# A change to a kernel

A Trainium2 kernel in raw Bass. Each change is traced through the code before it is run; then its result is given, and at the end why.

## The inputs

From the reference program:

~~~python
D_MODEL = 1024
BATCH = 1
SEQ = 512
DEPTH = 2
DEC_BATCH = 8
DEC_SEQ = 1
PAST_LEN = 1024
PAGE_SIZE = 128
N_A_LAYERS = DEPTH // 2
N_B_LAYERS = DEPTH - N_A_LAYERS
A_HEADS = 8
A_DK = D_MODEL // A_HEADS
A_DV = D_MODEL // A_HEADS
CONV_W = 4
CHUNK = 64
A_QKV = 2 * A_HEADS * A_DK + A_HEADS * A_DV
A_IN = A_QKV + A_HEADS * A_DV + 2 * A_HEADS
B_HEADS = 16
B_KV_HEADS = 4
B_HD = D_MODEL // B_HEADS
B_GROUP = B_HEADS // B_KV_HEADS
WINDOW = 128
BLOCK = 128
ROT_DIM = B_HD // 4
ROPE_THETA = 500000.0
D_FF = 2816
N_EXPERTS = 8
TOP_K = 2
D_FF_EXPERT = 1024
N_DENSE = (DEPTH + 1) // 2
N_MOE = DEPTH // 2
EPS = 1e-6
kernel_name = "yoco_gdn_swa_sink_moe_step"
~~~

The reference program's inputs, by name, type and shape:

~~~text
x_prompt: float32 [1, 512, 1024]
x_sample: float32 [8, 1, 1024]
state_conv: float32 [1, 8, 3, 3072]
state_delta: float32 [1, 8, 8, 128, 128]
cache_k_win: float32 [8, 128, 4, 64]
cache_v_win: float32 [8, 128, 4, 64]
a_norm: float32 [1, 1024]
a_w_in: float32 [1, 1024, 4112]
a_conv_w: float32 [1, 4, 3072]
a_A_log: float32 [1, 8]
a_dt_bias: float32 [1, 8]
a_o_norm: float32 [1, 128]
a_w_out: float32 [1, 1024, 1024]
kv_norm: float32 [1024]
w_kv: float32 [1024, 512]
k_norm: float32 [64]
b_norm: float32 [1, 1024]
b_w_q: float32 [1, 1024, 1024]
b_q_norm: float32 [1, 64]
b_sinks: float32 [1, 16]
b_w_o: float32 [1, 1024, 1024]
ffn_norm: float32 [2, 1024]
dense_w_gu: float32 [1, 1024, 5632]
dense_w_down: float32 [1, 2816, 1024]
moe_router: float32 [1, 1024, 8]
moe_router_b: float32 [1, 8]
moe_w_gu: float32 [1, 8, 1024, 2048]
moe_w_down: float32 [1, 8, 1024, 1024]
~~~

## The kernel

This version passes the check below. Parts that the changes do not touch are left out, as marked.

~~~python
from contextlib import ExitStack
import numpy as np
import concourse.bass as bass
from concourse import mybir
F32 = mybir.dt.float32
F32R = mybir.dt.float32r
I32 = mybir.dt.int32
ALU = mybir.AluOpType
ACT = mybir.ActivationFunctionType
AX = mybir.AxisListType.X
ds = bass.ds
D = 1024
# ... lines 13 to 16 left out
AH, DK = 8, 128
NQKV = 3 * AH
C = 128
# ... lines 20 to 127 left out
    c.P = ctx.enter_context(nc.psum_tensor("P", [128, 8, 512], F32))
# ... lines 129 to 138 left out
def load_chunk(c, sp, number, s, src, wait=True):
# ... lines 140 to 160 left out
def three_products(nc, out, w_hi, w_lo, x_hi, x_lo, first, last):
    for n, (w, x) in enumerate(((w_hi, x_hi), (w_hi, x_lo), (w_lo, x_hi))):
        for b in range(2):
            ins = nc.tensor.matmul(out[:, b], w, x[:, b * HALF:(b + 1) * HALF],
                                   start=(first and n == 0), stop=(last and n == 2))
# ... lines 166 to 179 left out
    def start(self, c, sp, wait=True):
# ... lines 181 to 520 left out
        ins = three_products(nc, out, w_hi[:, k], w_lo[:, k], c.x_hi[:, k], c.x_lo[:, k], k == 0, k == KT - 1)
    return ins
LEVELS = (2, 4, 8, 16, 32)
HL = AH // 2
class Lane:
    def __init__(self, c, name, steps):
        self.steps = steps
        self.sems = {who: c.sem(f"{name}_{who}") for who in steps}
        self.at = {who: 0 for who in steps}
    def done(self, ins, who, i, *steps):
        for step in steps:
            assert i * len(self.steps[who]) + self.steps[who].index(step) == self.at[who], (who, i, step)
            self.at[who] += 1
        return ins.then_inc(self.sems[who], len(steps))
    def after(self, eng, i, **steps):
        if 0 <= i < NCH:
            for who, step in steps.items():
                eng.wait_ge(self.sems[who], i * len(self.steps[who]) + self.steps[who].index(step) + 1)
def delta_phase(nc, c, io, L, sp_next, early, split):
    by_level = lambda *names: [f"{name}{s}" for s in LEVELS for name in names]
# ... lines 541 to 548 stand in the diff
                 "pool": ["E1"] + by_level("E")}),
        ("chain", {"pe": ["KS", "U", "S_add", "out", "o_back"],
                   "act": ["sq_o", "root_o"],
                   "dve": ["VS", "v", "v2", "S", "t", "r_o", "ON", "x"],
                   "pool": ["S_dec"]})))
    sem = lambda s: c.sem(f"delta_{s}")
    own, cleared, levelled, stored, last_added = (sem(s) for s in ("own", "cleared", "levelled", "stored", "last_added"))
    edge_turned, edge_read, edge_stored = (sem(f"edge_{s}") for s in ("turned", "read", "stored"))
    (s_loaded, s_decays, s_faded, s_cleared, s_gathered, s_padded, s_turned, s_read, s_masked, s_squared, s_rooted, s_scaled,
     s_scored, s_given, s_outer, s_updated, s_stored) = (c.sem(f"sample_{s}") for s in
        ("loaded", "decays", "faded", "cleared", "gathered", "padded", "turned", "read", "masked", "squared", "rooted", "scaled",
         "scored", "given", "outer", "updated", "stored"))
    L.s_stored, L.stored = s_stored, stored
    gates_pe, gates_dve = sem("gates_pe"), sem("gates_dve")
    ident, ones = cols(c, CI), cols(c, CONE)
    both = (0, 1)
    bank = lambda g, b: c.P[:, 4 * g + b].rearrange("p (h x) -> p h x", h=HL)
    half = lambda g, b, i: c.P[:, 4 * g + b, 256 * i:256 * i + 256].rearrange("p (h x) -> p h x", h=HL)
    heads = lambda g: slice(HL * g, HL * g + HL)
    tokens = lambda part, g, n: L.qkv[:, part * AH + HL * g:part * AH + HL * g + HL, n * C:(n + 1) * C]
    G = lambda g, n: L.G_tok[:, n, heads(g)]
    beta = lambda g, n: L.b_tok[:, n, heads(g)]
    big = lambda name, g, n=0: L.delta[g][name][n % len(L.delta[g][name])]
    small = lambda name, g, n: L.small[g][:, n % 2, L.small_at[name]:L.small_at[name] + HL]
# ... lines 573 to 575 left out
    def per_head(ap, width=C):
        return ap.unsqueeze(2).broadcast_to([ap.shape[0], HL, width])
    def for_heads(ap):
        return ap.unsqueeze(1).broadcast_to([ap.shape[0], HL, ap.shape[1]])
    upper, lower = slice(0, 64), slice(64, 128)
    eye = cols(c, CHALFEYE, 64)
    S = L.s_state
# ... lines 583 to 597 left out
    with nc.Block() as block:
# ... lines 599 to 617 left out
        @block.gpsimd
        def _(pool):
            low = pool.to_reg(NEG)
            nc.gpsimd.memset(s_tok[:], 0.0).then_inc(s_cleared, 1)
            pool.wait_ge(gates_pe, 2)
            for g in both:
                nc.gpsimd.memset(big("F", g), 0.0).then_inc(cleared, 1)
            def mask(g, n):
                prep[g].after(pool, n, dve="diff")
                prep[g].done(nc.gpsimd.affine_select(out=big("AT", g, n), in_=big("AT", g, n), compare_op=ALU.is_ge, fill=low, base=0,
                                                     pattern=[[0, HL], [1, C]], channel_multiplier=-1), "pool", n, "mask")
            def squares(g, n):
                prep[g].after(pool, n - 1, pe="ssq")
                prep[g].done(nc.gpsimd.tensor_tensor(big("SQ", g), tokens(0, g, n), tokens(0, g, n), ALU.mult), "pool", n, "sq_q")
            def scale(g, n):
                prep[g].after(pool, n, dve="c")
                LTc = big("LTc", g)
# ... lines 635 to 648 stand in the diff
                    pool.wait_ge(levelled, 16)
                    inv[g].after(pool, n - 1, pe="Y16")
                elif s == 2:
                    inv[g].after(pool, n - 1, pe="Y32")
                elif s == 4:
                    inv[g].after(pool, n, pe="E1", dve="W1")
                else:
                    inv[g].after(pool, n, pe=f"Y{s // 4}")
                inv[g].done(nc.gpsimd.tensor_tensor(E(g, s), big("LTc", g), for_heads(L.levels[:, s.bit_length() - 1]), ALU.mult),
                            "pool", n, f"E{s}")
            def decay_state(g, n):
                if n == 0:
                    chain[g].done(nc.gpsimd.memset(big("S", g, 1), 0.0), "pool", n, "S_dec")
                else:
                    prep[g].after(pool, n, act="e_last")
                    chain[g].after(pool, n - 1, dve="S", pe="out")
                    chain[g].done(nc.gpsimd.tensor_tensor(big("S", g, n + 1), big("S", g, n), per_head(small("e_last", g, n)), ALU.mult),
# ... lines 666 to 674 left out
                pool.wait_ge(s_scored, 1)
                pool.wait_ge(s_scaled, 4)
                nc.gpsimd.tensor_tensor(d_mask[:, k], prod[:, k].unsqueeze(1).broadcast_to([128, TS, 128]),
                                        cols(c, CPLACE, TS).unsqueeze(2).broadcast_to([128, TS, 128]), ALU.mult).then_inc(s_masked, 1)
            for step in (squares, mask):
                for g in both:
                    step(g, 0)
            for g in both:
                scale(g, 0)
                part(g, 0, 1)
            for g in both:
                part(g, 0, 2)
            for g in both:
                scale_corner(g, 0)
            for n in range(NCH):
                more, last = n + 1 < NCH, n == NCH - 1
                for s in LEVELS:
# ... lines 692 to 698 stand in the diff
                        for g in both:
                            mask(g, n + 1)
                    if s == 8:
                        for g in both:
                            decay_state(g, n)
                    if n == 0 and s == 16:
                        pool.wait_ge(edge_stored, 48)
                        for pad in pads:
                            nc.gpsimd.memset(pad, 0.0).then_inc(s_cleared, 1)
                    if n == 1:
                        fade_sample(LEVELS.index(s))
                    if n == 2 and s < 16:
                        fade_sample(5 + LEVELS.index(s))
                    if last and s in (2, 4):
                        mask_deltas(s // 4)
                if more:
                    for g in both:
                        scale(g, n + 1)
                        part(g, n + 1, 1)
                    for g in both:
# ... lines 719 to 726 stand in the diff
            def turn(to, of):
                for h in range(HL):
                    ins = pe.transpose(to[:, h], of[:, h], ident)
                return ins
            def full(to, lhs, rhs):
                for h in range(HL):
                    ins = pe.matmul(to[:, h], lhs[:, h], rhs[:, h], start=True, stop=True)
                return ins
            def blocks(to, lhs, rhs):
                for h in range(HL):
                    for rows in (upper, lower):
                        ins = pe.matmul(to[rows, h], lhs[rows, h], rhs[rows, h], start=True, stop=True)
                return ins
            def gates_turned():
                for n in range(NCH):
                    ins = pe.transpose(c.P[:, 0, n * 128:(n + 1) * 128], L.gate_rows[:, n * C:(n + 1) * C], ident)
                ins.then_inc(gates_pe, 1)
                pe.matmul(c.P[:, 1, 0:128], ones, L.gate_spread[:], start=True, stop=True).then_inc(gates_pe, 1)
            def gates_summed():
                pe.wait_ge(gates_dve, 2)
                pe.matmul(c.P[:, 2, 0:NCH * AH], cols(c, CU), L.g_tok[:].rearrange("p n h -> p (n h)"),
                          start=True, stop=True).then_inc(gates_pe, 1)
            def decay(g, n):
                prep[g].after(pe, n - 1, dve="bq")
                if n == 0:
                    pe.wait_ge(gates_dve, 4)
                for h in range(HL):
# ... lines 754 to 760 stand in the diff
                prep[g].done(full(bank(g, 3), tokens(1, g, n), tokens(1, g, n)), "pe", n, "kk")
            def query_scores(g, n):
                prep[g].after(pe, n, dve="LT")
                prep[g].done(full(bank(g, 3), tokens(1, g, n), tokens(0, g, n)), "pe", n, "qk")
            def values(g, n):
                prep[g].after(pe, n, dve="attn")
                prep[g].done(turn(bank(g, 3), tokens(2, g, n)), "pe", n, "v_tok")
            def query_sums(g, n):
                prep[g].after(pe, n, dve="VP", pool="sq_q")
                for h in range(HL):
                    ins = pe.matmul(c.P[:, 4 * g + 3, h:h + 1], big("SQ", g)[:, h], ones[:, 0:1], start=True, stop=True)
                prep[g].done(ins, "pe", n, "ssq")
            def first(g, n):
                inv[g].after(pe, n, pool="E1")
                inv[g].after(pe, n - 1, dve="XW32")
                if n == 0:
                    pe.wait_ge(edge_read, 6)
                for h in range(HL):
                    for rows in (upper, lower):
# ... lines 780 to 790 left out
            def join_one(g, n):
                inv[g].after(pe, n, dve="XW32")
                prep[g].after(pe, n, pool="LT12")
                for h in range(HL):
                    ins = pe.matmul(half(g, 0, 0)[lower, h], big("LT12", g, n)[upper, h], X(g)[upper, h], start=True, stop=True)
                inv[g].done(ins, "pe", n, "Y64")
            def join_two(g, n):
                inv[g].after(pe, n, act="Y64")
                for h in range(HL):
                    ins = pe.matmul(half(g, 0, 1)[upper, h], big("Y", g)[lower, h], W(g)[lower, h], start=True, stop=True)
                inv[g].done(ins, "pe", n, "W64")
            def recall(g, n):
                chain[g].after(pe, n - 1, dve="S")
                chain[g].after(pe, n - 1, dve="x")
                prep[g].after(pe, n, pool="k_dec")
                chain[g].done(full(bank(g, 2), tokens(1, g, n), big("S", g, n)), "pe", n, "KS")
            def solve(g, n):
                inv[g].after(pe, n, act="F12")
                prep[g].after(pe, n, dve="VP")
                if n:
                    chain[g].after(pe, n, dve="VS")
                else:
                    pe.wait_ge(s_given, 1)
                ins = full(bank(g, 2), big("F", g), big("VP", g, n))
                if n:
                    chain[g].done(ins, "pe", n, "U")
                else:
                    chain[g].done(ins, "pe", n, "KS", "U")
            def add_state(g, n):
                chain[g].after(pe, n, dve="v2")
                inv[g].after(pe, n + 1, act="Y2")
                ins = full(bank(g, 0), big("KS", g, n), big("WK", g))
                if n < NCH - 1:
                    chain[g].done(ins, "pe", n, "S_add")
                else:
# ... lines 826 to 839 stand in the diff
                    pe.matmul(bank(g, 1)[:, h], tokens(0, g, n)[:, h], big("S", g, n)[:, h], start=(h == 0), stop=False)
            def last_from_chunk(g, n):
                chain[g].after(pe, n, dve="v")
                for h in range(HL):
                    ins = pe.matmul(bank(g, 1)[:, h], big("AT", g, n)[:, h], big("VT", g)[:, h], start=False, stop=(h == HL - 1))
                chain[g].done(ins, "pe", n, "S_add", "out")
            def turn_back(g, n):
                chain[g].after(pe, n, dve="ON")
                chain[g].after(pe, n, dve="v2")
                chain[g].done(turn(bank(g, 2), big("VT", g)), "pe", n, "o_back")
            def edges(part):
                at = (4, 5, 6, 0, 1, 2)[part]
                for m in range(4):
                    ins = pe.transpose(c.P[0:11, at, m * 128:(m + 1) * 128], L.edge[:, part * 4 + m], ident)
                ins.then_inc(edge_turned, 1)
            def sample_rows():
                pe.wait_ge(s_gathered, 3)
# ... lines 857 to 866 left out
            def sample_scores():
                pe.wait_ge(s_padded, 2)
                pe.wait_ge(s_faded, AH)
                prep[0].after(pe, NCH - 1, dve="bq")
# ... lines 871 to 885 left out
            def sample_outer(q):
                k, gp, i = outers[q]
                if q == 0:
                    pe.wait_ge(s_masked, 2)
                    pe.wait_ge(s_given, 2)
                    pe.wait_ge(s_read, 4)
                    prep[1].after(pe, NCH - 1, dve="bq")
                else:
                    pe.wait_ge(s_updated, 2 * q)
                for j in range(2):
                    at = slice(32 * (2 * gp + j), 32 * (2 * gp + j) + 32)
                    ins = pe.matmul(c.P[:, 4 * j + 3].rearrange("p (r v) -> p r v", r=4), k_keep[at, k], d_mask[at, k, 4 * i:4 * i + 4],
                                    start=True, stop=True)
                ins.then_inc(s_outer, 1)
# ... lines 900 to 903 left out
            for g in both:
                decay(g, 0)
            for part in range(3, 6):
                edges(part)
            for step in (keys, key_scores, query_scores, first):
                for g in both:
                    step(g, 0)
            for n in range(NCH):
                more, last = n + 1 < NCH, n == NCH - 1
                for s in LEVELS:
                    for g in both:
                        level_one(g, n, s)
                    if s == 2 and n:
                        for g in both:
                            add_state(g, n - 1)
                        for g in both:
                            if more:
                                decay(g, n + 1)
                    if s == 2 and not n:
                        for g in both:
                            values(g, 0)
                    if s == 4 and n:
                        give_out(1, n - 1)
                    if more and s == 8:
                        for g in both:
                            keys(g, n + 1)
                    if more and s == 16:
                        for g in both:
                            key_scores(g, n + 1)
                    if last and s == 8:
                        sample_back()
                    if last and s >= 16:
                        sample_outer(1 if s == 16 else 3)
# ... lines 937 to 940 left out
                    if s == 2 and not n:
                        for step in (query_sums, lambda g, _: decay(g, 1)):
# ... lines 943 to 945 left out
                    if last and s >= 8:
                        sample_outer({8: 0, 16: 2, 32: 4}[s])
                    if s == 32 and n:
                        for g in both:
                            turn_back(g, n - 1)
                for g in both:
                    join_one(g, n)
                if more:
                    for g in both:
                        query_scores(g, n + 1)
                if n:
                    for g in both:
                        recall(g, n)
                for g in both:
                    join_two(g, n)
                if more:
                    for step in (first, values):
# ... lines 963 to 973 stand in the diff
                if n == NCH - 2:
# ... lines 975 to 984 stand in the diff
        def _(act):
            def copy(to, of, **more):
                return nc.scalar.activation(to, of, ACT.Copy, **more)
            def exp(to, of, ln, n, step):
                ln.done(nc.scalar.activation(to, of, ACT.Exp), "act", n, step)
# ... lines 990 to 998 stand in the diff
                exp(big("AT", g, n), big("AT", g, n), prep[g], n, "e_attn")
            def keys(g, n):
                prep[g].after(act, n, pe="k_tok")
                chain[g].after(act, n - 2, pe="S_add")
                prep[g].done(copy(big("KS", g, n), bank(g, 3)), "act", n, "k_copy")
            def key_sums(g, n):
                prep[g].after(act, n, act="k_copy")
                for h in range(HL):
                    ins = nc.scalar.activation(big("WK", g)[:, h], big("KS", g, n)[:, h], ACT.Square,
                                               accum_out=small("ssk", g, n)[:, h:h + 1])
                prep[g].done(ins, "act", n, "sq_k")
            def key_root(g, n):
                prep[g].after(act, n, act="sq_k")
                prep[g].done(nc.scalar.activation(small("rt", g, n), small("ssk", g, n), ACT.Sqrt, bias=cols(c, CEPS, 1)),
                             "act", n, "root")
            def level(g, n, s):
                inv[g].after(act, n, pe=f"Y{s}")
# ... lines 1016 to 1019 left out
            def corners(g, n):
# ... lines 1021 to 1025 left out
                inv[g].done(copy(F[upper, :, 0:64], W(g)[upper]), "act", n, "F11")
                inv[g].done(copy(F[lower, :, 64:128], W(g)[lower]), "act", n, "F22")
            def corner(g, n):
                inv[g].after(act, n, pe="W64")
                inv[g].done(copy(big("F", g)[upper, :, 64:128], half(g, 0, 1)[upper], scale=-1.0), "act", n, "F12")
            def square_out(g, n):
                chain[g].after(act, n, pe="out")
                if n < NCH - 1:
                    for h in range(HL):
                        ins = nc.scalar.activation(big("VT", g)[:, h], bank(g, 2)[:, h], ACT.Square, accum_out=small("so", g, n)[:, h:h + 1])
# ... lines 1036 to 1038 left out
            def root_out(g, n):
                chain[g].after(act, n, dve="t")
                chain[g].done(nc.scalar.activation(small("so", g, n), small("so", g, n), ACT.Sqrt), "act", n, "root_o")
# ... lines 1042 to 1054 left out
                ins.then_inc(s_squared, 1)
            def sample_roots():
                act.wait_ge(s_squared, 1)
                nc.scalar.activation(L.s_col[:, 0:4], L.s_col[:, 0:4], ACT.Sqrt, bias=cols(c, CEPS, 1)).then_inc(s_rooted, 1)
            def sample_take():
                act.wait_ge(s_scored, 1)
                act.wait_ge(s_scaled, 3)
                copy(q_mem, two(c.P[:, 3, 256:512])).then_inc(s_read, 1)
                prep[1].after(act, NCH - 1, pe="ssq")
                copy(k_keep, k_row).then_inc(s_read, 1)
            def sample_squares():
                act.wait_ge(s_scaled, 5)
                for k in range(2):
                    ins = nc.scalar.activation(junk[:, k], out[:, k], ACT.Square, accum_out=L.s_col[:, 2 * SO + k:2 * SO + k + 1])
                ins.then_inc(s_squared, 1)
                act.wait_ge(s_squared, 2)
                nc.scalar.activation(col(SO), col(SO), ACT.Sqrt, scale=1.0 / DK, bias=cols(c, CEPS, 1)).then_inc(s_rooted, 1)
# ... lines 1072 to 1078 stand in the diff
                more, last = n + 1 < NCH, n == NCH - 1
                for s in LEVELS:
                    for g in both:
                        level(g, n, s)
                    if more and s == 2:
                        for g in both:
                            decays(g, n + 1)
                    if n == 0 and s == 2:
                        nc.scalar.activation(L.s_decay[:], L.gb_sample[:, 0:AH * TS], ACT.Exp).then_inc(s_decays, 1)
                    if s == 4 and n:
                        for g in both:
                            square_out(g, n - 1)
                    if more and s == 8:
                        for step in (keys, mask):
                            for g in both:
                                step(g, n + 1)
                    if more and s == 16:
                        key_sums(0, n + 1)
                    if s == 16 and n:
                        for g in both:
                            root_out(g, n - 1)
                    if more and s == 32:
# ... lines 1101 to 1106 stand in the diff
                        sample_take()
                    if last and s == 4:
                        sample_squares()
                for step in (corners, join, corner):
                    for g in both:
                        step(g, n)
                if n == 0:
                    sample_roots()
            early.high(act, lambda eng: inv[0].after(eng, NCH - 1, act="F22", pe="W64"))
            for step in (square_out, root_out):
                for g in both:
                    step(g, NCH - 1)
            chain[0].after(act, NCH - 1, dve="x")
            chain[1].after(act, NCH - 1, pe="KS")
            split.high(nc, c, act, range(HL))
        @block.vector
        def _(dve):
            own_chain = Chain(dve, own)
            tt = lambda to, a, b, op: nc.vector.tensor_tensor(to, a, b, op)
            def left(g, n):
# ... lines 1127 to 1133 stand in the diff
                prep[g].after(dve, n, act="sq_k")
                cc, c2 = small("c", g, n), small("c2", g, n)
                own_chain.link(nc.vector.tensor_scalar(cc, small("ssk", g, n), EPS, None, ALU.add))
                own_chain.link(nc.vector.reciprocal(cc, cc))
                own_chain.link(tt(cc, cc, beta(g, n), ALU.mult))
                prep[g].done(tt(c2, cc, small("e_left", g, n), ALU.mult), "dve", n, "c")
            def key_scores(g, n):
                prep[g].after(dve, n, pe="kk", act="e_attn")
                inv[g].after(dve, n - 1, pool="E32")
                at, kk, LTc = big("AT", g, n), bank(g, 3), big("LTc", g)
                tt(LTc[upper], kk[upper, :, 0:64], at[upper, :, 0:64], ALU.mult)
                tt(LTc[lower], kk[lower, :, 64:128], at[lower, :, 64:128], ALU.mult)
                prep[g].done(tt(big("LT12", g, n)[upper], kk[upper, :, 64:128], at[upper, :, 64:128], ALU.mult), "dve", n, "LT")
# ... lines 1147 to 1155 stand in the diff
                prep[g].done(tt(big("VP", g, n), bank(g, 3), per_head(small("rt", g, n)), ALU.mult), "dve", n, "VP")
            def query_sums(g, n):
                prep[g].after(dve, n, pe="ssq")
                prep[g].done(nc.vector.tensor_scalar(small("bq", g, n), c.P[:, 4 * g + 3, 0:HL], EPS, EPS * DK, ALU.add, ALU.mult),
                             "dve", n, "bq")
            def first(g, n):
                inv[g].after(dve, n, pool="E1")
                inv[g].after(dve, n - 1, pe="W64", act="F22")
                inv[g].done(tt(W(g), for_heads(eye), E(g, 1), ALU.subtract), "dve", n, "W1")
                inv[g].after(dve, n, pe="E1")
                inv[g].done(tt(X(g), for_heads(eye), half(g, 1, 0), ALU.subtract), "dve", n, "X1")
            def level(g, n, s):
                inv[g].after(dve, n, pe=f"XW{s}")
                XW = big("XW", g).rearrange("p a h x -> p (a h x)")
                inv[g].done(tt(XW, XW, c.P[:, 4 * g + 1], ALU.subtract), "dve", n, f"XW{s}")
            def less_recalled(g, n):
                prep[g].after(dve, n, dve="VP")
                chain[g].after(dve, n, pe="KS")
                VP = big("VP", g, n)
                chain[g].done(tt(VP, VP, bank(g, 2), ALU.subtract), "dve", n, "VS")
            def new_values(g, n):
                chain[g].after(dve, n, pe="U")
                chain[g].after(dve, n - 1, pe="o_back")
                ins = tt(big("VT", g), bank(g, 2), per_head(small("c", g, n)), ALU.mult)
                if n:
                    chain[g].done(ins, "dve", n, "v")
                else:
                    chain[g].done(ins, "dve", n, "VS", "v")
            def state_values(g, n):
                prep[g].after(dve, n + 1, act="sq_k")
                chain[g].done(tt(big("WK", g), bank(g, 2), per_head(small("c2", g, n)), ALU.mult), "dve", n, "v2")
            def add_state(g, n):
# ... lines 1188 to 1195 left out
            def sums_out(g, n):
                so = small("so", g, n)
                chain[g].after(dve, n, act="sq_o")
                prep[g].after(dve, n, dve="bq")
                if n == NCH - 1:
                    own_chain.link(nc.vector.tensor_reduce(so, big("VT", g), AX, ALU.add))
                ins = nc.vector.scalar_tensor_tensor(so, so, 1.0 / DK, small("bq", g, n), ALU.mult, ALU.add)
# ... lines 1203 to 1206 left out
            def norm_out(g, n):
                so = small("so", g, n)
# ... lines 1209 to 1211 left out
                chain[g].done(tt(big("VT", g), bank(g, out_bank(n)), per_head(so), ALU.mult), "dve", n, "ON")
            def gate_out(g, n):
                chain[g].after(dve, n, pe="o_back")
                chain[g].done(nc.vector.scalar_tensor_tensor(tokens(2, g, n), bank(g, 2), c.vec[:, VO:VO + 1],
# ... lines 1216 to 1258 left out
            def sample_update(q):
                k, gp, i = outers[q]
                dve.wait_ge(s_outer, q + 1)
                for j in range(2):
                    p = (4 * k + 2 * gp + j) * TS + 4 * i
                    tt(S[:, p:p + 4], S[:, p:p + 4], c.P[:, 4 * j + 3].rearrange("p (r v) -> p r v", v=128), ALU.add).then_inc(s_updated, 1)
# ... lines 1265 to 1272 left out
            for g in both:
                left(g, 0)
            sample_gather()
            for g in both:
                diff(g, 0)
# ... lines 1278 to 1280 left out
            for step in (key_scores, factors, query_scores, first):
                for g in both:
                    step(g, 0)
            for n in range(NCH):
                more, last = n + 1 < NCH, n == NCH - 1
                for s in LEVELS:
                    if s == 2 and n:
                        for g in both:
                            add_state(g, n - 1)
                        for g in both:
                            if more:
                                left(g, n + 1)
                    if s == 2 and not n:
                        for g in both:
                            values(g, 0)
                    if more and s == 4:
                        for g in both:
                            diff(g, n + 1)
                    if last and s == 8:
                        sample_gate()
                    if s == 16 and n:
                        for g in both:
                            sums_out(g, n - 1)
                    if last and s == 16:
                        sample_update(0)
                        sample_update(1)
                    if last and s == 32:
                        sample_update(3)
# ... lines 1309 to 1319 stand in the diff
                    if last and s == 16:
                        sample_update(2)
                    if s == 16 and n:
                        for g in both:
                            norm_out(g, n - 1)
                    if more and s == 32:
                        for g in both:
                            factors(g, n + 1)
                    if s == 32 and n:
                        for g in both:
                            gate_out(g, n - 1)
                    if n == 0 and s == 8:
                        sample_dots()
                    if n == 1 and s == 2:
                        sample_pads()
                    if n == 1 and s == 8:
                        sample_factors()
                    if last and s == 2:
                        sample_deltas()
                    if last and s == 4:
                        sample_norm()
                    if last and s == 32:
                        sample_update(4)
                if more:
                    for g in both:
                        query_scores(g, n + 1)
                if n:
# ... lines 1347 to 1370 stand in the diff
        self.nc, self.c, self.st = nc, c, st
        self.halves = [slice(i * CHUNK // 2, (i + 1) * CHUNK // 2) for i in range(2)]
        self.hi_half = c.sem("early_hi_half")
    def high(self, act, free):
        nc, c = self.nc, self.c
        free(act)
        act.wait_ge(c.raw_loaded[0], 32 * (self.st.base // 2 + 1))
        for i, part in enumerate(self.halves):
            ins = nc.scalar.activation(c.w_hi[:, 0, part], c.w_raw[:, 0, part], ACT.Copy)
            ins.then_inc((self.hi_half, c.hi_done)[i], 1)
    def low(self, pool, free):
        nc, c = self.nc, self.c
        free(pool)
        for i, part in enumerate(self.halves):
            pool.wait_ge((self.hi_half, c.hi_done)[i], (1, self.st.base + 1)[i])
            ins = nc.gpsimd.tensor_tensor(c.w_lo[:, 0, part], c.w_raw[:, 0, part], c.w_hi[:, 0, part].bitcast(F32), ALU.subtract)
        ins.then_inc(c.lo_done, 1)
# ... lines 1388 to 1471 left out
def dense_phase(nc, c, io, inward, st_gu, st_down, sp_next, L, onward, nxt, sems):
# ... lines 1473 to 1475 left out
    with nc.Block() as block:
# ... lines 1477 to 1493 left out
        def _(pe):
            def gu(i, first):
                for j in range(2):
                    if first and j == 1:
                        inward.sum_up(c, pe, 2)
                        pe.wait_ge(inward.mean_ready, 1)
                    gate_up_tensor(nc, c, pe, st_gu.number(i, j), i * 2 + j, ready, gate_read, up_read, j,
                                   inward if first and j == 0 else None)
            from_first(pe, NFF // 2, gu)
            def down(i, last):
# ... lines 1504 to 1516 left out
        def _(act):
# ... lines 1518 to 1520 left out
            def gu(i, first=False, last=False):
                for j in range(2):
                    if last and j == 1:
# ... lines 1524 to 1526 left out
                    if first and j == 0:
# ... lines 1528 to 1532 left out
            gu(0, first=True)
            with act.Fori(1, NFF // 2 - 1) as i:
                gu(i)
            gu(NFF // 2 - 1, last=True)
# ... lines 1537 to 1550 left out
        def _(dve):
# ... lines 1552 to 1556 left out
            def gu(i, first=False, last=False):
                for j in range(2):
                    if last and j == 1:
# ... lines 1560 to 1562 left out
                    if first and j == 0:
# ... lines 1564 to 1574 left out
            gu(0, first=True)
            with dve.Fori(1, NFF // 2 - 1) as i:
                gu(i)
            gu(NFF // 2 - 1, last=True)
# ... lines 1579 to 1590 left out
class ExpertChunks:
# ... lines 1592 to 1625 left out
    def last(self, kind, e):
        return self.at[kind, e, KT - 1]
AHEAD = 5
def out_and_expert_phase(nc, c, io, L, st, xs, ys):
# ... lines 1630 to 1676 left out
    with nc.Block() as block:
        @block.sync
        def _(sp):
            st.rest(c, sp)
            bound = sp.alloc_register("sp_rounds")
            with sp.Fori(0, bound) as r:
# ... lines 1683 to 1695 left out
                for m in range(w.n):
# ... lines 1697 to 1699 left out
                    for e in range(NE - 2):
                        if m == w.last("down", e) + 9:
# ... lines 1702 to 1751 left out
        def _(pe):
# ... lines 1753 to 1790 left out
            with pe.Fori(0, bound) as r:
                def index(e, bank, at):
                    pe.wait_ge(picked, r * NE + (e + 1))
                    for first, many, col in ((0, BASE, at), (BASE, OVER, at + 1)):
                        for n, rows in blocks:
                            ins = pe.matmul(c.P[0:many, bank, col:col + 1], L.pick[0:rows, e % 2, n, first:first + many],
# ... lines 1797 to 1814 left out
                def products(kind, e, p, bank, over, at, hi, lo, extra):
# ... lines 1816 to 1827 left out
                    def more(used):
# ... lines 1829 to 1836 left out
                    if p % 2 == 0:
                        base(False)
                        yield
                        more(True)
                    else:
                        more(False)
# ... lines 1843 to 1965 left out
        def _(dve):
# ... lines 1967 to 2041 left out
            most, more = m1[:, 0:1], m1[:, 1:2]
            dve.wait_ge(g_diff, 1)
            reduce(most, c.P[:, 6, 64:64 + NE], ALU.max)
            ts(more, most, float(SLOTS), 1.0, ALU.is_gt, ALU.add)
            for r in range(2, ROUNDS):
                if r < ROUNDS - 1:
                    stt(more, most, float(SLOTS * r), more, ALU.is_gt, ALU.add)
                else:
                    nc.vector.scalar_tensor_tensor(L.rounds[:], most, float(SLOTS * r), more, ALU.is_gt, ALU.add)\
                        .then_inc(slots_ready, 1)
            bound = dve.alloc_register("dve_rounds")
            with dve.Fori(0, bound) as r:
# ... lines 2054 to 2068 left out
                def take_index(done, bank, first, many):
                    dve.wait_ge(indexed, r * NE + done)
                    of = c.P[:, bank, 0:2 * many].rearrange("p (e u) -> p e u", u=2)
                    nc.vector.tensor_copy(L.index[:, first:first + many], of[:, :, 0])
                    nc.vector.tensor_copy(L.index[0:OVER, NE + first:NE + first + many], of[0:OVER, :, 1]).then_inc(index_ready, 1)
# ... lines 2074 to 2390 left out
def attend_phase(nc, c, L):
# ... lines 2392 to 2400 left out
    for step, after in (("one3", 13), ("one2", 9), ("one1", 6), ("one0", 3)):
# ... lines 2402 to 2405 left out
    keys = lambda i: 128 * blocks(i)
    bank = lambda x: 2 * (where[x] % 2)
    def scores(i):
        return c.P[:, bank(i):bank(i) + 2].rearrange("p b (g k) -> p (b g) k", g=2)[:, :, 0:keys(i)]
    probs = lambda i: L.probs[:, i % 3, :, 0:keys(i)]
    stat = lambda i, n: L.p_stat[:, i % 3, n]
    RAW, NEGM, SINK, DEN = range(4)
    first = lambda i: 4 * at(i)[1] + 2 * at(i)[2]
    factor = lambda i: L.q_sums[:, first(i):first(i) + 2, 2 * at(i)[0]:2 * at(i)[0] + 2].rearrange("p t g -> p g t")
# ... lines 2415 to 2426 left out
    with nc.Block() as block:
        @block.tensor
        def _(pe):
            def wait_slot(x):
# ... lines 2431 to 2433 left out
                last = turns[n]
                if last not in range(N):
                    pe.wait_ge({"one0": one_copied, "one1": one_scores, "one2": one_copied, "one3": one_out}[last],
                               {"one0": 2, "one1": 2, "one2": 4, "one3": 2}[last])
                else:
                    pe.wait_ge(weighed, last + 1)
            def score(i):
# ... lines 2441 to 2444 left out
                for g in range(2):
                    pe.matmul(scores(i)[:, 2 * g:2 * g + 2], L.ident_r[:], L.mask_r[:, :, 256 - keys(i):256], start=True, stop=False)
                for t in range(2):
                    for g in range(2):
                        ins = pe.matmul(scores(i)[:, 2 * g + t], L.q[half(g), first(i) + t, blk * 128:(blk + 1) * 128],
                                        L.kv[half(g), j, (blk + 1) * 128 - keys(i):(blk + 1) * 128], start=False, stop=t == 1)
# ... lines 2451 to 2461 left out
            def values(i):
# ... lines 2463 to 2515 left out
            for n, x in enumerate(turns):
                issue(n + 2)
                if x in range(N):
                    turn(x)
                    if x:
                        values(x - 1)
            values(N - 1)
# ... lines 2523 to 2646 left out
        def _(pool):
            for i in range(N):
                pool.wait_ge(scaled, i + 1)
                nc.gpsimd.tensor_tensor(probs(i), probs(i), stat(i, DEN).unsqueeze(2).broadcast_to([128, GQ, keys(i)]),
# ... lines 2651 to 2654 left out
def decoder_step(nc, io):
# ... lines 2656 to 2670 left out
    with ExitStack() as whole:
        c = shared_buffers(nc, whole)
        before = nc.snapshot_sems()
# ... lines 2674 to 2677 left out
        nothing = lambda sp: None
        with ExitStack() as layer_a:
# ... lines 2680 to 2717 left out
            with ExitStack() as ctx:
                [L.s_state] = alloc(layer_a, s_state=[128, AH * TS, 128])
                names = ("ssk", "e_left", "e_last", "rt", "c", "c2", "bq", "so")
                L.small_at = {name: HL * i for i, name in enumerate(names)}
                at = c.base["conv_state"]
                L.small = [placed(nc, f"delta_small{g}", [128, 2, HL * len(names)], F32, at + 256 * g) for g in range(2)]
# ... lines 2724 to 2735 left out
                kept = ({"AT": own[2:4], "KS": own[4:6], "VP": own[6:8], "ER": own[8:9], "VT": own[9:10], "WK": own[10:11],
                         "F": own[11:12], "SQ": scratch[0:1]},
                        {"AT": w_hi[4:6], "KS": w_hi[6:8], "VP": w_lo[4:6], "ER": w_lo[6:7], "VT": w_lo[7:8], "WK": scratch[1:2],
                         "F": own[12:13], "SQ": pair[0:1]})
                L.delta = []
                for g, inverse in enumerate((w_hi, w_lo)):
# ... lines 2742 to 2744 left out
                    bufs["LT12"] = halved(inverse[1])
# ... lines 2746 to 2847 left out
~~~

## The check

Each version is built for the chip and then run in the instruction-level simulator with its race detector on. The run must end, and the outputs must be finite and agree with the reference within bounds. A version can fail by a data race, a semaphore race, a deadlock, NaN or inf, wrong values, a read of memory that it has not written, or a refusal by the build. The simulator fills memory that was never written with NaN and refuses most reads of bytes that still belong to an earlier tile.

## Change 1, to the kernel above

~~~diff
--- before.py
+++ after.py
@@ -541,8 +541,8 @@
     prep, inv, chain = ([Lane(c, f"{what}{g}", steps) for g in range(2)] for what, steps in (
         ("prep", {"pe": ["decay", "k_tok", "kk", "qk", "v_tok", "ssq"],
                   "act": ["e_last", "e_left", "e_row", "k_copy", "e_attn", "sq_k", "root"],
-                  "dve": ["left", "diff", "LT", "c", "attn", "VP", "q_dec", "bq"],
-                  "pool": ["sq_q", "mask", "LT", "LT12", "k_dec"]}),
+                  "dve": ["left", "diff", "LT", "c", "attn", "VP", "bq"],
+                  "pool": ["sq_q", "mask", "LT", "LT12", "q_dec", "k_dec"]}),
         ("inv", {"pe": ["E1"] + by_level("Y", "XW") + ["Y64", "W64"],
                  "act": by_level("Y") + ["F11", "F22", "Y64", "F12"],
                  "dve": ["W1", "X1"] + by_level("XW"),
@@ -635,14 +635,17 @@
                 prep[g].done(nc.gpsimd.tensor_tensor(LTc, LTc, per_head(small("c", g, n), 64), ALU.mult), "pool", n, "LT")
             def scale_corner(g, n):
                 LT12 = big("LT12", g, n)
-                ins = nc.gpsimd.tensor_tensor(LT12[upper], LT12[upper], per_head(small("c", g, n)[upper], 64), ALU.mult)
+                prep[g].done(nc.gpsimd.tensor_tensor(LT12[upper], LT12[upper], per_head(small("c", g, n)[upper], 64), ALU.mult),
+                             "pool", n, "LT12")
+            def decay(g, n):
+                prep[g].after(pool, n, pe="qk", act="e_row", pool="sq_q")
+                ins = nc.gpsimd.tensor_tensor(tokens(0, g, n), tokens(0, g, n), big("ER", g), ALU.mult)
                 if n:
-                    prep[g].done(ins, "pool", n, "LT12")
+                    prep[g].done(ins, "pool", n, "q_dec")
+                    ins = nc.gpsimd.tensor_tensor(tokens(1, g, n), tokens(1, g, n), big("ER", g), ALU.mult)
+                    prep[g].done(ins, "pool", n, "k_dec")
                 else:
-                    prep[g].done(ins, "pool", n, "LT12", "k_dec")
-            def decay_keys(g, n):
-                prep[g].after(pool, n, pe="qk", act="e_row")
-                prep[g].done(nc.gpsimd.tensor_tensor(tokens(1, g, n), tokens(1, g, n), big("ER", g), ALU.mult), "pool", n, "k_dec")
+                    prep[g].done(ins, "pool", n, "q_dec", "k_dec")
             def part(g, n, s):
                 if s == 1:
                     prep[g].after(pool, n, pool="LT")
@@ -692,7 +695,10 @@
                     if s < 32:
                         for g in both:
                             part(g, n, 2 * s)
-                    if more and s == 2:
+                    if s == 2:
+                        for g in both:
+                            decay(g, n)
+                    if more and s == 4:
                         for g in both:
                             squares(g, n + 1)
                     if more and s == 4:
@@ -719,8 +725,6 @@
                         part(g, n + 1, 2)
                     for g in both:
                         scale_corner(g, n + 1)
-                    for g in both:
-                        decay_keys(g, n + 1)
             early.low(pool, lambda eng: inv[1].after(eng, NCH - 1, pe="W64", act="F22"))
         @block.tensor
         def _(pe):
@@ -754,7 +758,7 @@
                     ins = pe.transpose(bank(g, 3)[:, h], G(g, n)[:, h:h + 1].broadcast_to([128, 128]), ident)
                 prep[g].done(ins, "pe", n, "decay")
             def keys(g, n):
-                prep[g].after(pe, n, dve="diff")
+                prep[g].after(pe, n, dve="diff", act="e_row")
                 prep[g].done(turn(bank(g, 3), tokens(1, g, n)), "pe", n, "k_tok")
             def key_scores(g, n):
                 prep[g].after(pe, n, act="k_copy")
@@ -826,14 +830,14 @@
                     ins.then_inc(last_added, 1)
             def give_out(g, n):
                 chain[g].after(pe, n, dve="v")
-                prep[g].after(pe, n, dve="q_dec")
+                prep[g].after(pe, n, pool="q_dec")
                 for h in range(HL):
                     if n:
                         pe.matmul(bank(g, 2)[:, h], tokens(0, g, n)[:, h], big("S", g, n)[:, h], start=True, stop=False)
                     ins = pe.matmul(bank(g, 2)[:, h], big("AT", g, n)[:, h], big("VT", g)[:, h], start=(n == 0), stop=True)
                 chain[g].done(ins, "pe", n, "out")
             def last_from_state(g, n):
-                prep[g].after(pe, n, dve="q_dec")
+                prep[g].after(pe, n, pool="q_dec")
                 chain[g].after(pe, n - 1, dve="S")
                 inv[g].after(pe, n, dve="XW32")
                 for h in range(HL):
@@ -963,11 +967,13 @@
                         for g in both:
                             step(g, n + 1)
                 if last:
+                    sample_outer(5)
                     for g in both:
                         last_from_state(g, n)
-                    sample_outer(5)
                 for g in both:
                     solve(g, n)
+                if last:
+                    sample_outer(6)
                 if more:
                     for g in both:
                         query_sums(g, n + 1)
@@ -975,10 +981,9 @@
                     sample_scores()
             for g in both:
                 last_from_chunk(g, NCH - 1)
-            sample_outer(6)
+            sample_outer(7)
             for g in both:
                 add_state(g, NCH - 1)
-            sample_outer(7)
             for g in both:
                 turn_back(g, NCH - 1)
         @block.scalar
@@ -990,9 +995,11 @@
             def decays(g, n):
                 prep[g].after(act, n, dve="left")
                 chain[g].after(act, n - 2, pool="S_dec")
-                prep[g].after(act, n - 1, pool="k_dec")
                 exp(small("e_last", g, n), bank(g, 3)[:, :, C - 1], prep[g], n, "e_last")
                 exp(small("e_left", g, n), small("e_left", g, n), prep[g], n, "e_left")
+            def row_decays(g, n):
+                prep[g].after(act, n, dve="diff")
+                prep[g].after(act, n - 1, pool="k_dec")
                 exp(big("ER", g), bank(g, 3), prep[g], n, "e_row")
             def mask(g, n):
                 prep[g].after(act, n, pool="mask")
@@ -1072,7 +1079,7 @@
             nc.scalar.activation(L.s_col[:, 0:1], cols(c, CEPS, 1), ACT.Exp)
             for part in range(3):
                 edges(part)
-            for step in (decays, keys, mask, key_sums, key_root):
+            for step in (decays, row_decays, keys, mask, key_sums, key_root):
                 for g in both:
                     step(g, 0)
             for n in range(NCH):
@@ -1101,6 +1108,9 @@
                         key_sums(1, n + 1)
                         for g in both:
                             key_root(g, n + 1)
+                    if more and s == 4:
+                        for g in both:
+                            row_decays(g, n + 1)
                     if n == 0 and s == 4:
                         sample_rows()
                     if last and s == 2:
@@ -1127,7 +1137,7 @@
                 prep[g].after(dve, n, pe="decay")
                 prep[g].done(tt(small("e_left", g, n), bank(g, 3)[:, :, C - 1], G(g, n), ALU.subtract), "dve", n, "left")
             def diff(g, n):
-                prep[g].after(dve, n, act="e_row")
+                prep[g].after(dve, n, act="e_left")
                 chain[g].after(dve, n - 2, pe="out")
                 prep[g].done(tt(big("AT", g, n), bank(g, 3), per_head(G(g, n)), ALU.subtract), "dve", n, "diff")
             def factors(g, n):
@@ -1147,9 +1157,6 @@
             def query_scores(g, n):
                 prep[g].after(dve, n, pe="qk")
                 prep[g].done(tt(big("AT", g, n), bank(g, 3), big("AT", g, n), ALU.mult), "dve", n, "attn")
-            def queries(g, n):
-                prep[g].after(dve, n, pool="sq_q")
-                prep[g].done(tt(tokens(0, g, n), tokens(0, g, n), big("ER", g), ALU.mult), "dve", n, "q_dec")
             def values(g, n):
                 prep[g].after(dve, n, pe="v_tok", act="root")
                 chain[g].after(dve, n - 2, pe="U")
@@ -1309,11 +1316,9 @@
                     for g in both:
                         level(g, n, s)
                     if s == 2 and not n:
-                        for step in (queries, query_sums):
+                        for step in (query_sums, lambda g, _: left(g, 1)):
                             for g in both:
                                 step(g, 0)
-                        for g in both:
-                            left(g, 1)
                     if more and s == 16:
                         for g in both:
                             key_scores(g, n + 1)
@@ -1347,24 +1352,26 @@
                     for g in both:
                         less_recalled(g, n)
                 if more:
-                    for step in (first, values, queries):
+                    for step in (first, values):
                         for g in both:
                             step(g, n + 1)
                 if last:
                     sample_update(5)
-                for step in (new_values, state_values):
-                    for g in both:
-                        step(g, n)
+                for g in both:
+                    new_values(g, n)
                 if more:
                     for g in both:
                         query_sums(g, n + 1)
+                for g in both:
+                    state_values(g, n)
+                if last:
+                    sample_update(6)
             for g in both:
                 sums_out(g, NCH - 1)
-            sample_update(6)
-            for step in (norm_out, gate_out, add_state):
+            sample_update(7)
+            for step in (add_state, norm_out, gate_out):
                 for g in both:
                     step(g, NCH - 1)
-            sample_update(7)
             split.low(nc, c, dve, range(1))
 class EarlyWeights:
     def __init__(self, nc, c, st):
~~~

### Trace

1. The hunks, in order.
- Lane lists: `q_dec` leaves prep `dve` (8 to 7 steps) and joins prep `pool` (5 to 6: sq_q, mask, LT, LT12, q_dec, k_dec).
- Pool: `scale_corner` signals only `LT12`; a new `decay` scales `tokens(0)` and `tokens(1)` by `ER`; `decay_keys` goes.
- Pool loop: `decay(g, n)` at s == 2; `squares(g, n + 1)` moves to s == 4; the trailing `decay_keys` call goes.
- PE `keys` also waits `act="e_row"`; `give_out` and `last_from_state` wait `pool="q_dec"`.
- PE tail: `sample_outer(5)`, `(6)`, `(7)` move earlier (banks 3 and 7).
- ACT: `row_decays` splits from `decays`, waits `diff` and `k_dec` of n - 1, and is called at s == 4.
- DVE: `diff` waits `e_left`; `queries` goes; the tail is reordered (`query_sums`, `state_values`, `sample_update(6)`, `(7)`, `add_state`).

2. Does the `Lane.done` assert hold? Pool, lane g: chunk 0 issues sq_q, mask, LT, LT12 in the prologue (indices 0 to 3), then `decay(g, 0)` gives `q_dec`, `k_dec` together (4, 5). At s == 4 come sq_q(1) and mask(1) (6, 7), at the loop end LT(1), LT12(1) (8, 9), and at n = 1, s == 2 q_dec, k_dec (10, 11). The last chunk follows the same pattern. ACT: e_last, e_left at s == 2, e_row at s == 4, k_copy and e_attn at s == 8, then sq_k, root; the prologue order matches. DVE: left, diff, LT, c, attn in the prologue, then VP and bq at s == 2, then `left(g, 1)` at index 7. In later trips VP(n + 1) and bq(n + 1) close the chunk. All asserts are met.

3. Are the new operands legal? `decay` runs on GpSimd with `tokens` and `ER`, all in SBUF. `row_decays` reads `bank(g, 3)` from ScalarE, which may read PSUM. `ER` is first written by `row_decays(g, 0)`, and `decay(g, 0)` waits `act="e_row"`.

4. Bank `4g + 3` after `decay` on PE. Its readers are `left` (DVE), `e_last` (ACT), `diff` (DVE) and `e_row` (ACT). The Trainium skill, page "PSUM — Partial Sum Buffer", counts a ScalarE read against a VectorE read of one bank and quadrant as a collision, so the four need a chain. `decays` waits `dve="left"`. `diff` waits `act="e_left"`, which for n = 0 is value 2 and includes the `e_last` increment. `row_decays` waits `dve="diff"`. PE `keys` waits both `diff` and `e_row` before it overwrites the bank. The chain is complete.

5. Readers of `tokens(0, g, n)` before the scaling: `squares` on Pool and `qk` on PE. `decay` waits `pe="qk"` and `pool="sq_q"`. Readers of `tokens(1, g, n)`: k_tok, kk and qk on PE. `query_scores` waits `dve="LT"`, which follows kk, and kk waits `k_copy`, which follows k_tok. After the scaling, `recall` waits `pool="k_dec"` (value 12 for n = 1), and `give_out` and `last_from_state` wait `q_dec`. Since q_dec and k_dec are now two Pool instructions on one semaphore, can value 11 be met by the second? Each core runs its share of the two in order, so the first completes on all cores no later than the second.

6. Reuse of the single `ER`: `row_decays(g, n)` waits `prep[g].after(act, n - 1, pool="k_dec")`, value 6n, which counts both Pool reads. Closed by that line.

7. Is there a wait cycle? ACT at trip n, s == 4 waits k_dec(n) and diff(n + 1). Pool issues `decay(g, n)` at s == 2 of trip n, needing qk(n), which PE issued in trip n - 1, and e_row(n), issued by ACT in trip n - 1. DVE `diff(g, n + 1)` needs e_left(n + 1) from ACT s == 2, which needs `left(g, n + 1)`. For n = 0 that follows `query_sums(g, 0)`, which waits ssq(0), and PE issues ssq(0) and `decay(g, 1)` at s == 2. PE Y8 needs `part(g, n, 8)`, issued at s == 4 ahead of `squares(g, n + 1)`. That `squares` waits ssq(n), already issued, and Pool `mask` waits diff(n + 1), which does not need ACT s == 4. PE `keys` at s == 8 needs e_row from ACT s == 4. Every edge points backwards.

8. DVE `query_sums(g, n + 1)` now sits between `new_values` and `state_values`. It waits ssq(n + 1), which PE issues after `solve` with `dve="VP", pool="sq_q"`, both earlier. It writes `bq` in slot (n + 1) % 2, last read by `sums_out(g, n - 1)` at s == 16 of the same trip; its results were consumed through `root_out` and `norm_out`. `state_values` still reads `bank(g, 2)` ahead of `turn_back`, which waits `v2`.

9. The sample tail. `sample_outer(q)` waits `s_updated >= 2 * q`, so 5, 6, 7 wait 10, 12, 14. `sample_update(q)` waits `s_outer >= q + 1`. PE: outer(5), `last_from_state`, `solve`, outer(6), `last_from_chunk`, outer(7), `add_state`, `turn_back`. DVE: update(4), `less_recalled`, update(5), `new_values`, `state_values`, update(6), `sums_out`, update(7), `add_state`, `norm_out`, `gate_out`. `solve` needs VS, which DVE issues before update(5). outer(6) needs update(5), which needs only outer(5). `last_from_chunk` needs `v`. update(6) needs outer(6), already issued. `sums_out` needs sq_o after `out`. outer(7) needs update(6), which precedes `sums_out`. PE `add_state` needs v2 and follows outer(7); DVE `add_state` follows update(7). `turn_back` needs ON, which comes from `norm_out` after DVE `add_state`; PE `add_state` is issued before `turn_back`. Banks 3 and 7 alternate strictly through `s_outer` and `s_updated`. No cycle appears.

10. Does the chain assert survive `add_state` before `norm_out` in the last chunk? The DVE list is VS, v, v2, S, t, r_o, ON, x. The passing code ran `sums_out`, `norm_out`, `gate_out`, `add_state`, so `add_state` cannot be signalling S after x there. PE uses `last_added` for n = NCH - 1, which agrees. The bodies of DVE `add_state` and the end of `sums_out` are left out.

11. Waits that went with removed code. `queries` carried `pool="sq_q"` for DVE; the writer is now Pool and holds that wait. `decays` lost `k_dec` of n - 1, but it no longer touches `ER`; its `e_last` slot keeps `S_dec` of n - 2, and `e_left` waits `left`. `diff` lost `e_row` and keeps `chain[g].after(dve, n - 2, pe="out")` for `AT`. The end of DVE is now `gate_out` before `split.low`, whose waits are left out; `add_state` and update(7) moved earlier, not later. No buffer grows.

12. Values. For n = 0 only the queries are scaled, and `give_out(g, 0)` skips the state matmul. For n ≥ 1 both are scaled once by the same `ER`, after qk. `squares` still reads the unscaled queries.

13. Weighing. No fault follows from the printed lines. The riskiest new access is the ACT read of `bank(g, 3)` in `row_decays`, now later than `diff` and near the PE overwrite in `keys`. It is closed by `prep[g].after(act, n, dve="diff")` and `prep[g].after(pe, n, dve="diff", act="e_row")`. The residual risk lies in the reordered tail, whose bodies are partly left out. The version is expected to pass.

Verdict before the run: it passes the check (chance of passing: 80 in 100).

### Result

The version passed the check.

## Why change 1 passed

A near version failed with a data race:

~~~text
PsumBankConflict: PSUM bank conflict (core 0): Activation READ(P) and the earlier DVE READ(P) both use PSUM bank 3, partitions 0-31, and nothing orders them: the earlier instruction is DVE instruction #192 and engine Activation is only synchronized with DVE instructions through #188.
Prior Instruction I-5326 : DVE TensorTensor wait:S[prep0_act]>=2 out=[dt.float32@delta_own_set+1024:[[6656, 128], [1, 512]]] in=[dt.float32@P_set+1536:[[4096, 128], [1, 512]], dt.float32@G_tok_set:[[32, 128], [1, 4], [0, 128]]] op=AluOpType.subtract  update:S[prep0_dve]++1
[cut]
~~~

From that version to this one:

~~~diff
--- before.py
+++ after.py
@@ -999,5 +999,5 @@
                 exp(small("e_left", g, n), small("e_left", g, n), prep[g], n, "e_left")
             def row_decays(g, n):
-                prep[g].after(act, n, pe="decay")
+                prep[g].after(act, n, dve="diff")
                 prep[g].after(act, n - 1, pool="k_dec")
                 exp(big("ER", g), bank(g, 3), prep[g], n, "e_row")
~~~

The exposed place is `bank(g, 3)` after PE's `decay`, which DVE (`left`, `diff`) and ACT (`e_last`, `e_row`) both read. Before the change `diff` waited `act="e_row"`, so both ACT reads came before `diff`. The change makes `diff` wait only `act="e_left"`, so `exp(big("ER", g), bank(g, 3), ...)` needs an order of its own against `diff`.

The rule comes from the Trainium skill, page "PSUM — Partial Sum Buffer": two engines on one bank and quadrant at once collide, reads against reads included. The message applies the same rule. `prep[g].after(act, n, dve="diff")` puts `e_row` behind `diff`, and PE `keys` waits `dve="diff", act="e_row"` before it overwrites the bank.

The near version waited `pe="decay"`, which orders ACT after the writer but not after the other reader. Its prior instruction I-5326 is `diff(0, 0)`: a subtract, waiting `S[prep0_act]>=2` (`e_left` of chunk 0), reading `P_set+1536`, which is 3 × 512, bank 3. The ACT side is cut from the message; among the printed ACT reads of bank 3 in chunk 0, only `row_decays(0, 0)` had no order against `diff`, and its wait is the one line that differs. ACT was synchronized with DVE only through #188, likely `left`, while `diff` is #192. By the skill page such an overlap raises `PSUM_COLLISION` and can return wrong data; on a chip this was not run.

The trace in hindsight. Step 4 decided it: it chained the four readers of bank `4g + 3` and named `dve="diff"` in `row_decays`, the line the near version lacked. 

Step 8 tested `state_values` only against `turn_back`. `give_out` also writes `bank(g, 2)` and its only wait on DVE is `dve="v"`; for lane 1 it is covered because PE `add_state` waits `dve="v2"` at s == 2, ahead of `give_out(1, n - 1)` at s == 4. Lane 0's call is not printed.

Step 7 (the waits of Y8), steps 9 and 10 (DVE `add_state`, `norm_out`, the end of `sums_out`) and step 11 (`split.low`) rested on left-out lines. The pass settles those doubts for the simulator run.

To carry over. When a change moves a PSUM read or loosens a wait between ScalarE and VectorE, list every reader of that bank and check that each pair on different engines is ordered, not only each reader against the writer.
